# A change to a kernel

A Trainium2 kernel in raw Bass for eight cores. Each change is traced through the code before it is run; then its result is given, and at the end why.

## The inputs

From the reference program:

~~~python
D_MODEL = 1024
BATCH = 8
SEQ = 2048
DEPTH = 1
N_HEADS_A = 8
HEAD_DIM_A = 64
V_DIM_A = 2 * HEAD_DIM_A
QK_WIDTH = N_HEADS_A * 2 * HEAD_DIM_A
ATTN_WIDTH = N_HEADS_A * V_DIM_A
Q_BLOCK = 128
N_GROUPS_B = 8
CHUNK = 128
GMLP_WIDTH = 1024
GROUP_DIM_B = GMLP_WIDTH // N_GROUPS_B
N_BUCKETS = 32
MAX_DISTANCE = 128
D_FF = 2816
N_SUBLAYERS = 3
N_BRANCHES = 2
EPS = 1e-6
COL_Q = 0
COL_K = COL_Q + QK_WIDTH
COL_V = COL_K + QK_WIDTH
COL_U = COL_V + ATTN_WIDTH
COL_GV = COL_U + GMLP_WIDTH
COL_GATE = COL_GV + GMLP_WIDTH
IN_COLS = COL_GATE + N_BRANCHES * D_MODEL
kernel_name = "hybrid_diffattn_gmlp_macaron_adaln"
def setup_inputs(seed: int = 0) -> dict:
    key = jax.random.key(seed)
    ks = jax.random.split(key, 32)
    f32 = jnp.float32
    L, D = DEPTH, D_MODEL
    def nrm(k, shape, fan_in):
        return jax.random.normal(k, shape, f32) * (fan_in ** -0.5)
    def gain(k, shape):
        return 1.0 + 0.05 * jax.random.normal(k, shape, f32)
    return {
        "x": jax.random.normal(ks[0], (BATCH, SEQ, D), f32),
        "c": jax.random.normal(ks[1], (BATCH, D), f32),
        "w_ada": nrm(ks[2], (L, D, N_SUBLAYERS * 3 * D), D) * 0.5,
        "b_ada": 0.02 * jax.random.normal(ks[3], (L, N_SUBLAYERS * 3 * D), f32),
        "w_ffn1_gate": nrm(ks[4], (L, D, D_FF), D),
        "w_ffn1_up": nrm(ks[5], (L, D, D_FF), D),
        "w_ffn1_down": nrm(ks[6], (L, D_FF, D), D_FF),
        "w_in": nrm(ks[7], (L, D, IN_COLS), D),
        "q_norm_g": gain(ks[8], (L, HEAD_DIM_A)),
        "k_norm_g": gain(ks[9], (L, HEAD_DIM_A)),
        "lam_q1": 0.1 * jax.random.normal(ks[10], (L, HEAD_DIM_A), f32),
        "lam_k1": 0.1 * jax.random.normal(ks[11], (L, HEAD_DIM_A), f32),
        "lam_q2": 0.1 * jax.random.normal(ks[12], (L, HEAD_DIM_A), f32),
        "lam_k2": 0.1 * jax.random.normal(ks[13], (L, HEAD_DIM_A), f32),
        "subln_g": gain(ks[14], (L, V_DIM_A)),
        "rel_bias_table": 0.5 * jax.random.normal(ks[15], (N_BUCKETS, N_HEADS_A), f32),
        "gmlp_ln_g": gain(ks[16], (L, GMLP_WIDTH)),
        "gmlp_ln_b": 0.02 * jax.random.normal(ks[17], (L, GMLP_WIDTH), f32),
        "w_spatial": nrm(ks[18], (L, N_GROUPS_B, CHUNK, CHUNK), CHUNK),
        "b_spatial": 1.0 + 0.05 * jax.random.normal(ks[19], (L, N_GROUPS_B, CHUNK), f32),
        "w_a_proj": nrm(ks[20], (L, ATTN_WIDTH, D), ATTN_WIDTH),
        "w_b_proj": nrm(ks[21], (L, GMLP_WIDTH, D), GMLP_WIDTH),
        "w_o": nrm(ks[22], (L, D, D), D),
        "w_ffn2_gate": nrm(ks[23], (L, D, D_FF), D),
        "w_ffn2_up": nrm(ks[24], (L, D, D_FF), D),
        "w_ffn2_down": nrm(ks[25], (L, D_FF, D), D_FF),
    }
~~~

## The kernel

This version passes the check below. Parts that the changes do not touch are left out, as marked.

~~~python
import math
import numpy as np
from contextlib import ExitStack
import concourse.bass as bass
import concourse.mybir as mybir
from concourse.bass_utils import run_bass_kernel_spmd
F32 = mybir.dt.float32
BF16 = mybir.dt.bfloat16
U8 = mybir.dt.uint8
AF = mybir.ActivationFunctionType
ALU = mybir.AluOpType
D = 1024
S = 2048
DFF = 2816
NCH = 8
NT = 4
TB = 512
H = 8
EPS = 1e-6
COL_Q, COL_K, COL_V, COL_U, COL_GV, COL_GATE = 0, 1024, 2048, 3072, 4096, 5120
SLOT = 6144
NSLOT = 3
NFG = 11
LAM_INIT = 0.8 - 0.6 * math.exp(-0.3 * 0)
A_BADA = 0
A_GQ = 72
A_GK = 73
A_GSUB = 74
A_LAM = 75
A_ID = A_LAM + 256
A_GSB = A_ID + 128
NA = A_GSB + 128
B_TRI = 0
B_WST = 128
B_LNG = B_WST + 1024
B_LNB = B_LNG + 8
B_BS = B_LNB + 8
NB = B_BS + 1024
def _pk(W, c0, c1):
    n = c1 - c0
    return np.ascontiguousarray(W[:, c0:c1].reshape(8, 128, n).transpose(1, 0, 2).reshape(128, 8 * n))
Q_PLAN = {3: [("u", 0), ("b", 2), ("a", 0), ("a", 2)],
# ... lines 43 to 46 left out
def slice_list():
    order = [("ada", k) for k in range(18)] + [("ffn1", g) for g in range(NFG)]
    order += [(k, i) for k in ("u", "gv") for i in range(2)] + [("b", i) for i in range(4)]
    order += [("att", h) for h in range(H)] + [("a", i) for i in range(4)] + [("wo", i) for i in range(2)]
    return order + [("ffn2", g) for g in range(NFG)]
def slice_size(kind):
    return {"ada": 4096, "ffn1": 6144, "ffn2": 6144, "att": 3072}.get(kind, 4096)
def build_wblob(inp):
    w_ada = inp["w_ada"][0]
    w_in = inp["w_in"][0]
    parts = []
    for kind, i in slice_list():
        if kind == "ada":
            a = _pk(w_ada, 512 * i, 512 * i + 512)
        elif kind in ("ffn1", "ffn2"):
            if kind == "ffn1":
                Wg, Wu, Wd = inp["w_ffn1_gate"][0], inp["w_ffn1_up"][0], inp["w_ffn1_down"][0]
            else:
                Wg, Wu, Wd = inp["w_ffn2_gate"][0], inp["w_ffn2_up"][0], inp["w_ffn2_down"][0]
            wd = Wd[256 * i:256 * i + 256, :].reshape(2, 128, 1024).transpose(1, 0, 2).reshape(128, 2048)
            a = np.concatenate([_pk(Wg, 256 * i, 256 * i + 256), _pk(Wu, 256 * i, 256 * i + 256), wd], axis=1)
        elif kind == "att":
            a = np.concatenate([_pk(w_in, COL_Q + 128 * i, COL_Q + 128 * i + 128),
                                _pk(w_in, COL_K + 128 * i, COL_K + 128 * i + 128),
# ... lines 71 to 84 left out
        parts.append(a.astype(np.float32, copy=False))
    return np.ascontiguousarray(np.concatenate(parts, axis=1))
def rel_bucket_np(n):
    n = np.asarray(n)
    max_exact = 16
    nf = np.maximum(n, 1).astype(np.float32)
    large = max_exact + (np.log(nf / np.float32(max_exact)) / np.float32(math.log(128 / max_exact))
                         * np.float32(32 - max_exact)).astype(np.int32)
    large = np.minimum(large, 31)
    return np.where(n < max_exact, n, large)
def build_consts(inp):
    cA = np.zeros((128, NA), np.float32)
    cA[:, A_BADA:A_BADA + 72] = inp["b_ada"][0].reshape(72, 128).T
    cA[:, A_GQ] = np.tile(inp["q_norm_g"][0], 2)
    cA[:, A_GK] = np.tile(inp["k_norm_g"][0], 2)
# ... lines 100 to 119 left out
def slice_offsets():
    offs, o = {}, 0
    for key in slice_list():
        offs[key] = o
        o += slice_size(key[0])
    return offs, o
B_UNITS = [(i, T, dd) for i0 in (0, 2) for T in range(4) for i in (i0, i0 + 1) for dd in range(2)]
Q_ORDER = (7, 0, 6, 1, 5, 2, 4, 3)
UNITS = (("q", 3), ("k", 0), ("k", 1), ("k", 2), ("k", 3), ("q", 0), ("q", 2), ("q", 1))
UNIT_RANK = {("q", 3): 1, ("q", 0): 2, ("q", 2): 3, ("q", 1): 4, ("k", 0): 1, ("k", 1): 2, ("k", 2): 3, ("k", 3): 4}
MM_TURNS = (0, 8, 9, 16, 18, 24, 27, 32)
NRM_TURNS = (4, 14, 16, 22, 24, 29, 32, 36)
V_TURNS = (4, 14, 22, 29)
T0 = -20
LAG_T = 6
def attention_steps():
    return [(h, Qb, jp) for h in range(H) for Qb in Q_ORDER
            for jp in [Qb] + [Qb - 1] * (Qb > 0) + list(range(Qb - 1))]
def attention_fill():
    fill = {}
    first = {"nrm": [T0 + 2 * u + 3 for u in range(8)], "mm": [T0 + 2 * u for u in range(8)],
             "v": [T0 + 1 + 4 * u for u in range(4)]}
    later = {"nrm": NRM_TURNS, "mm": MM_TURNS, "v": V_TURNS}
    for kind in ("nrm", "mm", "v"):
        for h in range(H):
            for u, t in enumerate(later[kind] if h else first[kind]):
                fill.setdefault(36 * max(h - 1, 0) + t, []).append((kind, h, u))
    for n, t in enumerate(MM_TURNS):
        fill.setdefault(36 * (H - 1) + t, []).append(("ag", n, 0))
    return fill
def ring_table(order, banks):
    bank, before = {}, {}
    for n, key in enumerate(order):
        bank[key] = banks[n % len(banks)]
        before[key] = order[n - len(banks)] if n >= len(banks) else None
    return bank, before
def ffn1_steps():
    out = []
    for N in range(4):
# ... lines 159 to 165 left out
    out += [("ada", 4), ("ada", 5)]
    halves = [("D", i, p) for i in range(44) for p in range(2)]
    at = 0
    def down():
        nonlocal at
        key = halves[at]
        out.append(key)
        at += 1
        i, p = key[1:]
        if p == 1 and 7 <= i <= 40 and (i - 7) % 3 == 0:
            out.append(("ada", 6 + (i - 7) // 3))
        out.extend({(40, 1): [("sq", 4, 0, 8)], (41, 0): [("sum", 4), ("rs", 4)],
                    (42, 1): [("mod", 5, 0, 4)]}.get((i, p), []))
    down()
    down()
    for i in range(4, 44):
        out.append(("G", i, 0))
        down()
        if i < 8:
            down()
# ... lines 186 to 196 left out
def ffn2_steps():
    out = [("sq", 11, 0, 8), ("G", 0, 0), ("mod", 10, 0, 2), ("G", 0, 1), ("sum", 11), ("rs", 11), ("mod", 10, 2, 4)]
    after = {("G", 1, 0): [("mod", 10, 4, 6)], ("G", 1, 1): [("mod", 10, 6, 8)], ("G", 2, 0): [("mod", 11, 0, 3)],
             ("G", 2, 1): [("mod", 11, 3, 6)], ("D", 1, 1): [("mod", 11, 6, 8)]}
    for i in range(44):
        for p in range(2):
            for key in [("G", i + 1, p)] * (i < 43) + [("D", i, p)]:
                out += [key] + after.get(key, [])
    return out
def ffn_banks(steps):
    ring = []
    for key in steps:
        if key[0] == "D":
            ring += [("down", key[1], 4 * key[2] + d) for d in range(4)]
        elif key[0] in ("sum", "ada"):
            ring.append(key)
    return ring_table(ring, (4, 5, 6, 7))
def gmlp_steps():
    out = []
    after = {0: [("sq", 6, 0, 3)], 1: [("sq", 6, 3, 6)], 2: [("sq", 6, 6, 8), ("mod", 5, 4, 5)],
             3: [("mod", 5, 5, 6), ("sum", 6), ("rs", 6)], 4: [("mod", 5, 6, 7)],
             5: [("mod", 5, 7, 8), ("sq", 7, 0, 2)], 6: [("sq", 7, 2, 4)], 7: [("sq", 7, 4, 6)], 8: [("sq", 7, 6, 8)],
             9: [("sum", 7), ("rs", 7)], 11: [("mod", 7, 0, 1)], 12: [("mod", 7, 1, 2)],
             13: [("mod", 7, 2, 4), ("mask",)], 14: [("mod", 7, 4, 5)], 15: [("mod", 7, 5, 6)]}
# ... lines 221 to 252 left out
def last_steps(NS):
    out = []
    for n in range(8):
        out.append(("turn", NS + n))
        if n % 2 == 0:
            out.append(("ag", 8 + n // 2))
    for n in range(32):
        out.append(("ay", n))
        if 8 <= n < 28:
            out.append(("ag", n + 4))
    return out
def build_program():
# ... lines 265 to 267 left out
    NS = len(steps)
# ... lines 269 to 278 left out
    F_STEPS = (ffn1_steps(), ffn2_steps())
    G_STEPS = gmlp_steps()
    A_STEPS = last_steps(NS)
    fbank, fbefore = zip(*(ffn_banks(s) for s in F_STEPS))
    ubank, ubefore = ring_table([k for k in G_STEPS if k[0] in ("u", "b")], (0, 1))
    pbank, pbefore = ring_table(p_order, (6, 7))
    fixes = []
    nfix = 0
    for h, Qb, jp in steps:
        nfix += 2 if jp == Qb else 1 if jp == Qb - 1 else 0
        fixes.append(nfix)
    xT_d = nc.dram_tensor("xT", [D, S], F32, kind="ExternalInput").ap()
    cv_d = nc.dram_tensor("cv", [128, 8], F32, kind="ExternalInput").ap()
    cA_d = nc.dram_tensor("cA", [128, NA], F32, kind="ExternalInput").ap()
    cB_d = nc.dram_tensor("cB", [128, NB], F32, kind="ExternalInput").ap()
    cC_d = nc.dram_tensor("cC", [32, 264], F32, kind="ExternalInput").ap()
    wb_d = nc.dram_tensor("wblob", [128, WTOT], F32, kind="ExternalInput").ap()
    out_d = nc.dram_tensor("outT", [D, S], F32, kind="ExternalOutput").ap()
    scr_h = nc.dram_tensor("ebscr", [8, 384], BF16, kind="Internal")
    xs_d = nc.dram_tensor("xspill", [NT, 128, 8 * TB], F32, kind="Internal").ap()
    xT_v = xT_d.rearrange("(c p) t -> p c t", p=128)
    out_v = out_d.rearrange("(c p) t -> p c t", p=128)
    with ExitStack() as st:
        def sem(name):
            return st.enter_context(nc.semaphore(name))
        ARENA = 212000
        arena = st.enter_context(nc.sbuf_tensor("arena", [128, ARENA], U8))
        psum = st.enter_context(nc.psum_tensor("psum", [128, 8, 512], F32))
        def view(off, dtype, n):
            nb = n * (4 if dtype == F32 else 2)
            assert off % 4 == 0 and off + nb <= ARENA, (off, nb)
            return arena[:, off:off + nb].bitcast(dtype)
        class Room:
            def __init__(self, at, end):
                self.at, self.end = at, end
            def take(self, dtype, n):
                v = view(self.at, dtype, n)
                self.at += ((n * (4 if dtype == F32 else 2) + 3) // 4) * 4
                assert self.at <= self.end, (self.at, self.end)
                return v
        X_OFF, H_OFF, W_OFF = 0, 65536, 98304
        C_OFF = W_OFF + 36864
        P_OFF = C_OFF + 9216
        U_OFF = P_OFF + 32768
        xb = [view(X_OFF + T * 16384, F32, 8 * TB).rearrange("p (c t) -> p c t", c=8) for T in range(NT)]
        hb = [view(H_OFF + T * 8192, BF16, 8 * TB).rearrange("p (c t) -> p c t", c=8) for T in range(NT)]
        def h_tok(kc, t0, n):
            return hb[t0 // TB][:, kc, t0 % TB:t0 % TB + n]
# ... lines 327 to 329 left out
        ada_w = [view((H_OFF if k < 4 else P_OFF) + 8192 * (k % 4), BF16, 4096) for k in range(18)]
        q_place = {key: (s, n) for s, keys in Q_PLAN.items() for n, key in enumerate(keys)}
        room = Room(C_OFF, P_OFF)
        cA = room.take(F32, NA)
        modT = room.take(F32, 72)
        der = room.take(F32, 48)
        cvs = room.take(F32, 8)
        sc_bf = room.take(BF16, 8)
        ones_b = room.take(BF16, 128)
        bo_b = room.take(BF16, 128)
        idb = room.take(BF16, 128)
        gsb = room.take(F32, 128)
        EB2 = room.take(BF16, 2048).rearrange("p (h q) -> p h q", h=8)
        lamw = room.take(F32, 16)
        gqk = room.take(F32, 1)
        half_neg = room.take(F32, 1)
        room = Room(U_OFF + 24576, ARENA)
        cC = room.take(F32, 264)
        ebrow = room.take(BF16, 384)
        lamtmp = room.take(F32, 128)
        lv = cA[:, A_LAM:A_LAM + 256]
        neg_lam = lamw[:, 4:5]
        gq = cA[:, A_GQ:A_GQ + 1]
        gk = cA[:, A_GK:A_GK + 1]
        g1h = der[:, 40:48]
        class FfnRoom:
            def __init__(self, at):
                r = Room(at, at + 32768)
                self.sq = [r.take(BF16, TB) for _ in range(8)]
                self.tmp = [r.take(F32, TB) for _ in range(2)]
                self.rs = [r.take(F32, TB) for _ in range(4)]
                self.sg = [r.take(F32, TB) for _ in range(2)]
                self.hid = [r.take(BF16, 2 * TB).rearrange("p (j t) -> p j t", j=2) for _ in range(4)]
        fr = [FfnRoom(U_OFF), FfnRoom(P_OFF)]
        norm_room = [fr[0], fr[0], fr[1]]
        norm_sh = [modT[:, 0:8], modT[:, 24:32], modT[:, 48:56]]
        norm_sc = [der[:, 0:8], der[:, 16:24], der[:, 24:32]]
        ffn_hg = [der[:, 8:16], der[:, 32:40]]
        bufA = view(P_OFF, BF16, 8 * S).rearrange("p (c t) -> p c t", c=8)
        gu = bufA
        mbuf = view(U_OFF, BF16, 8 * S).rearrange("p (c t) -> p c t", c=8)
        tbr = [view(U_OFF + 32768, F32, TB), view(W_OFF + 32768, F32, TB), view(W_OFF + 34816, F32, TB)]
        room = Room(X_OFF, X_OFF + 32768)
        cBs = room.take(F32, NB)
# ... lines 374 to 383 left out
        room = Room(X_OFF, H_OFF)
        qTs = [room.take(BF16, S) for _ in range(2)]
        kTs = [room.take(BF16, S) for _ in range(2)]
        VW = 130
# ... lines 388 to 396 left out
        room.at = max(room.at, X_OFF + 49280)
# ... lines 398 to 400 left out
        room = Room(t_end, H_OFF)
# ... lines 402 to 406 left out
        s_adaw = [sem("ada_slot_loaded%d" % i) for i in range(8)]
# ... lines 408 to 410 left out
        s_set = sem("constants_set")
        s_lam = sem("lambda_steps")
        s_lexp = sem("lambda_exps")
        s_silc = sem("silu_of_c")
        s_ebm = sem("bias_row_mm")
        s_ebx = sem("bias_row_exp")
        s_ebw = sem("bias_row_stored")
        s_eb = sem("bias_tile_loaded")
        s_ada = sem("ada_mm")
        s_mod = sem("mod_added")
        s_der = sem("mod_derived")
        s_sq = sem("norm_squares")
        s_sum = sem("norm_sums")
        s_ln = sem("norm_logs")
        s_rs = sem("norm_rs")
        s_nt = sem("first_norm_scaled")
        s_h1 = sem("first_h_written")
        s_nx = sem("norm_scaled")
        s_h = sem("h_written")
# ... lines 430 to 492 left out
        def q_loaded(key):
            slot, n = q_place[key]
            return s_wq[slot], 16 * (n + 1)
        def q_slot(key):
            return qslot[q_place[key][0]]
        def f_slot(f, g):
            return (g + 2 * f) % 3
        def f_loaded(f, g):
            return s_wf[f_slot(f, g)], 16 * ((0, (4, 4, 3)[f_slot(f, g)])[f] + g // 3 + 1)
        def w8(ap, n):
            return ap.rearrange("p (k n) -> p k n", k=n)
        def norm_index(N):
            return N - 4 if N < 6 else N - 5
        def h_ready(T):
            return (s_h6, 8) if T == 2 else (s_h, 8 * norm_index(4 + T) + 8)
        def qk_done(n):
            h, u = divmod(n, 8)
            what, T = UNITS[u]
            return (s_qn if what == "q" else s_kn), 4 * h + UNIT_RANK[UNITS[u]]
        def sp_program(sp):
            sp.dma_start(out=cA[:], in_=cA_d).then_inc(s_const, 16)
            sp.dma_start(out=cvs[:], in_=cv_d).then_inc(s_const, 16)
            sp.dma_start(out=cC[0:32, :], in_=cC_d).then_inc(s_const, 16)
            sp.wait_ge(s_ebx, 1)
            sp.dma_start(out=scr_h.ap(), in_=ebrow[0:8, :]).then_inc(s_ebw, 16)
            sp.wait_ge(s_ebw, 16)
            sp.wait_ge(s_adaw[5], 16)
            for k in range(128):
                sp.dma_start(out=EB2[k:k + 1, :, :],
                             in_=bass.AP(scr_h, 127 - k, [[0, 1], [384, 8], [1, 256]])).then_inc(s_eb, 16)
            for T in range(NT):
                sp.wait_ge(s_res[0], 8 * (40 + T) + 8)
                sp.dma_start(out=xs_d[T], in_=view(X_OFF + T * 16384, F32, 8 * TB)).then_inc(s_xs[T], 16)
            sp.wait_ge(s_nx, 16)
            sp.wait_ge(s_sq, 48)
            sp.wait_ge(s_xs[0], 16)
            sp.wait_ge(s_xs[1], 16)
            sp.dma_start(out=cBs[:], in_=cB_d).then_inc(s_cB, 16)
            sp.wait_ge(s_a, 64)
            sp.wait_ge(s_my, 8)
            for T in range(NT):
                sp.wait_ge(s_xs[T], 16)
                if T == 3:
                    sp.wait_ge(s_m, 32)
                sp.dma_start(out=view(X_OFF + T * 16384, F32, 8 * TB), in_=xs_d[T]).then_inc(s_xr[T], 16)
            for T in range(NT):
                for d in range(NCH):
                    sp.wait_ge(s_res[1], 8 * (40 + T) + d + 1)
                    sp.dma_start(out=out_v[:, d, T * TB:(T + 1) * TB], in_=xb[T][:, d, :]).then_inc(s_out, 16)
            sp.wait_ge(s_out, 16 * 32)
        def pool_x(pool, T):
            pool.dma_start(out=xb[T], in_=xT_v[:, :, T * TB:(T + 1) * TB]).then_inc(s_x[T], 16)
        def pool_ada(pool, k):
            if k >= 8:
                pool.wait_ge(s_ada, k - 3)
            pool.dma_start(out=ada_w[k][:], in_=wb_d[:, offs[("ada", k)]:offs[("ada", k)] + 4096]).then_inc(s_adaw[k % 8], 16)
        def pool_ffn(pool, f, g):
            o = offs[(("ffn1", "ffn2")[f], g)]
            sl, sm = fslot[f_slot(f, g)], s_wf[f_slot(f, g)]
            if (f, g) == (0, 0):
                pool.dma_start(out=sl[:, 0:4096], in_=wb_d[:, o:o + 4096]).then_inc(sm, 16)
                return
            if g >= 3:
                pool.wait_ge(s_down[f], 32 * (g - 2))
            pool.dma_start(out=sl[:], in_=wb_d[:, o:o + 6144]).then_inc(sm, 16)
        def pool_q(pool, key):
            n = slice_size(key[0])
            pool.dma_start(out=q_slot(key)[:, 0:n], in_=wb_d[:, offs[key]:offs[key] + n]).then_inc(q_loaded(key)[0], 16)
        def pool_norm(pool, N):
            k, T = divmod(N, 4)
            ro = norm_room[k]
            pool.wait_ge(s_rs, N + 1)
            for c in range(NCH):
                n = 8 * norm_index(N) + c
                if n >= 2:
                    pool.wait_ge(s_h, n - 1)
                pool.tensor_tensor(ro.tmp[n % 2][:], xb[T][:, c, :], ro.rs[N % 4][:], ALU.mult).then_inc(s_nx, 1)
        def pool_ln(pool, tt):
            sta = stb[tt % 3]
            pool.wait_ge(s_ba, tt + 1)
            if tt == 0:
                pool.wait_ge(s_set, 6)
            if tt >= 3:
                pool.wait_ge(s_vn, tt - 2)
            pool.tensor_scalar(sta[:, 14:15], sta[:, 13:14], EPS, None, ALU.add).then_inc(s_le, 1)
            pool.wait_ge(s_le, tt + 1)
            pool.tensor_tensor(sta[:, 15:16], sta[:, 14:15], half_neg[:, 0:1], ALU.pow).then_inc(s_lr, 1)
            pool.wait_ge(s_lr, tt + 1)
            pool.tensor_scalar(sta[:, 16:17], sta[:, 12:13], sta[:, 15:16], -1.0, ALU.mult, ALU.mult).then_inc(s_lb, 1)
        def pool_turn(pool, t):
            if t >= 0 and t % 36 == 0 and 2 <= t // 36 + 2 < H:
# ... lines 584 to 598 left out
        def pool_program(pool):
# ... lines 600 to 604 left out
            o = offs[("ffn1", 0)]
            pool.dma_start(out=fslot[0][:, 4096:6144], in_=wb_d[:, o + 4096:o + 6144]).then_inc(s_wd0, 16)
            pool_ada(pool, 4)
            pool_ada(pool, 5)
            pool_ffn(pool, 0, 1)
            pool_ada(pool, 6)
            pool_ffn(pool, 0, 2)
            pool_ada(pool, 7)
            for g in range(3, NFG):
                pool_ffn(pool, 0, g)
                pool_ada(pool, g + 5)
            pool_ada(pool, 16)
            pool_ada(pool, 17)
            pool.wait_ge(s_down[0], 32 * 9)
            pool_q(pool, ("u", 0))
            pool.wait_ge(s_down[0], 32 * 10)
            pool_q(pool, ("u", 1))
            pool_norm(pool, 4)
            pool_norm(pool, 5)
            pool.wait_ge(s_down[0], 32 * 11)
            pool_q(pool, ("gv", 0))
            pool_q(pool, ("gv", 1))
# ... lines 627 to 675 left out
        def pe_norm(pe, N, bank):
            ro = norm_room[N // 4]
            for c in range(NCH):
                pe.wait_ge(s_sq, 8 * N + c + 1)
                mm = pe.matmul(psum[:, bank, :], ones_b[:], ro.sq[c][:], start=(c == 0), stop=(c == NCH - 1))
            mm.then_inc(s_sum, 1)
        def pe_ring_free(pe, f, key):
# ... lines 683 to 690 left out
            elif old[0] == "ada":
                pe.wait_ge(s_mod, old[1] + 1)
            else:
                pe.wait_ge(s_ln, old[1] + 1)
        def pe_ada(pe, k):
            key = ("ada", k)
            w = w8(ada_w[k][:], 8)
            bank = fbank[0][key]
            pe.wait_ge(s_adaw[k % 8], 16 * (k // 8 + 1))
            if k == 0:
                pe.wait_ge(s_silc, 1)
            pe_ring_free(pe, 0, key)
            for sub in range(4):
                for kc in range(NCH):
                    mm = pe.matmul(psum[:, bank, sub:sub + 1], w[:, kc, sub * 128:(sub + 1) * 128],
                                   sc_bf[:, kc:kc + 1], start=(kc == 0), stop=(kc == NCH - 1))
            mm.then_inc(s_ada, 1)
        def pe_gate_up(pe, f, i, j):
            g, T = divmod(i, 4)
# ... lines 710 to 745 left out
        def pe_ffn(pe, f):
            for key in F_STEPS[f]:
                if key[0] == "sum":
                    pe_ring_free(pe, f, key)
                    pe_norm(pe, key[1], fbank[f][key])
                elif key[0] == "ada":
                    pe_ada(pe, key[1])
                elif key[0] == "G":
                    pe_gate_up(pe, f, key[1], key[2])
                elif key[0] == "D":
                    pe_down(pe, f, key[1], key[2])
        def pe_ubank_free(pe, key):
            old = ubefore[key]
            if old is None:
                pe.wait_ge(s_silu[0], 88)
            elif old[0] == "u":
                pe.wait_ge(s_u, old[1] + 1)
            else:
                pe.wait_ge(s_mb, old[1] + 1)
# ... lines 765 to 866 left out
        def pe_a_gate(pe, n, bank):
            i, T, dd = n // 8, (n % 8) // 2, n % 2
            if n % 8 == 0:
                pe.wait_ge(*q_loaded(("a", i)))
            wg = w8(q_slot(("a", i))[:, 2048:4096], 8)
            for kc in range(NCH):
                mm = pe.matmul(psum[:, bank, :], wg[:, kc, dd * 128:(dd + 1) * 128], hb[T][:, kc, :],
                               start=(kc == 0), stop=(kc == NCH - 1))
            mm.then_inc(s_ga, 1)
# ... lines 876 to 926 left out
        def pe_values(pe, s):
# ... lines 928 to 937 left out
            for sub in range(2):
                if diag and s > 0:
                    pe.wait_ge(s_od, 2 * block_of[s - 1] + sub + 1)
                for jj in range(2):
                    if diag and jj > sub:
# ... lines 943 to 1012 left out
        def pe_program(pe):
            pe.wait_ge(s_const, 48)
            pe.matmul(psum[0:8, 7, 0:256], cC[0:32, 0:8], cC[0:32, 8:264], start=True, stop=True).then_inc(s_ebm, 1)
            pe.wait_ge(s_set, 3)
            pe_ffn(pe, 0)
            pe_gmlp(pe)
            for t in range(NS):
                pe_turn(pe, t)
            pe_last(pe)
            pe_out(pe)
            pe_ffn(pe, 1)
        def act_squares(act, N, cs):
# ... lines 1025 to 1028 left out
                    act.wait_ge(s_x[T], 16)
                elif k == 1:
                    act.wait_ge(s_res[0], 8 * (40 + T) + 8)
                else:
                    act.wait_ge(s_xo, 8 * T + 8)
                    if T == 0:
                        act.wait_ge(s_ya, 32)
                if N > 0:
                    act.wait_ge(s_sum, N)
            for c in cs:
                act.activation(ro.sq[c][:], xb[T][:, c, :], AF.Square).then_inc(s_sq, 1)
        def act_rs(act, N, bank):
            ro = norm_room[N // 4]
            rs = ro.rs[N % 4]
            act.wait_ge(s_sum, N + 1)
            if 4 <= N < 8:
                act.wait_ge(s_nt, 8 * (N - 3))
            act.activation(rs[:], psum[:, bank, :], AF.Ln, bias=EPS, scale=1.0 / D).then_inc(s_ln, 1)
            act.wait_ge(s_ln, N + 1)
            act.activation(rs[:], rs[:], AF.Exp, scale=-0.5).then_inc(s_rs, 1)
        def act_norm(act, N, c0, c1):
            k, T = divmod(N, 4)
            ro, sc, sh = norm_room[k], norm_sc[k], norm_sh[k]
            if c0 == 0:
                act.wait_ge(s_der, (1, 3, 5)[k])
                act.wait_ge(s_mod, (4, 12, 18)[k])
                if k == 1:
                    act.wait_ge(s_up[0], 2 * (40 + T) + 2)
# ... lines 1057 to 1063 left out
        def act_h(act, T, half):
            ro, sh = norm_room[0], norm_sh[0]
            act.wait_ge(s_der, 1)
            act.wait_ge(s_ada, 4)
            for c in range(4 * half, 4 * half + 4):
                n = 8 * T + c
                act.wait_ge(s_nt, n + 1)
                act.activation(hb[T][:, c, :], ro.tmp[n % 2][:], AF.Identity, bias=sh[:, c:c + 1]).then_inc(s_h1, 1)
        def act_ffn(act, f):
            for key in F_STEPS[f]:
                if key[0] == "sq":
                    act_squares(act, key[1], range(*(key[2:] or (0, 8))))
                elif key[0] == "mod":
                    act_norm(act, *key[1:])
                elif key[0] == "rs":
                    act_rs(act, key[1], fbank[f][("sum", key[1])])
                elif key[0] == "nt":
                    act_h(act, key[1], key[2])
                elif key[0] == "G":
                    n = 2 * key[1] + key[2]
                    act.wait_ge(s_gate[f], n + 1)
                    if n >= 2:
                        act.wait_ge(s_hid[f], n - 1)
                    act.activation(fr[f].sg[key[2]][:], psum[:, key[2], :], AF.Silu).then_inc(s_silu[f], 1)
        def act_gmlp(act):
            act.wait_ge(s_ada, 18)
            for key in G_STEPS:
                if key[0] == "u":
                    n = key[1]
                    T, c = divmod(n, 8)
                    act.wait_ge(s_um, n + 1)
                    act.activation(gu[:, c, T * TB:(T + 1) * TB], psum[:, ubank[("u", n)], :], AF.Gelu).then_inc(s_u, 1)
                elif key[0] == "mod":
                    act_norm(act, *key[1:])
                elif key[0] == "sq":
                    act_squares(act, key[1], range(*key[2:]))
                elif key[0] == "rs":
                    act_rs(act, key[1], key[1])
                elif key[0] == "gv":
                    tt, half = key[1:]
                    n = 2 * tt + half
                    act.wait_ge(s_gvm, n + 1)
                    if tt == 0:
                        act.wait_ge(s_cB, 16)
                    if half == 0 and tt >= 2:
                        act.wait_ge(s_vn, tt - 1)
                        act.wait_ge(s_ba, tt - 1)
                    act.activation(gfb[tt % 2][:, half * 512:(half + 1) * 512], psum[:, 4 + half, :],
                                   AF.Gelu).then_inc(s_gv, 1)
                elif key[0] == "nv":
                    tt = key[1]
                    sta = stb[tt % 3]
                    act.wait_ge(s_lb, tt + 1)
                    act.wait_ge(s_gv, 2 * tt + 2)
                    if tt >= 3:
                        act.wait_ge(s_f, 2 * (tt - 2))
                    act.activation(vnb[tt % 3][:], gfb[tt % 2][:], AF.Identity, bias=sta[:, 16:17],
                                   scale=sta[:, 15:16]).then_inc(s_vn, 1)
                elif key[0] == "b":
                    n = key[1]
                    act.wait_ge(s_gb, n + 1)
                    if n >= 3:
                        act.wait_ge(s_mb, n - 2)
                    act.activation(tbr[n % 3][:], psum[:, 2 + n % 2, :], AF.Tanh, scale=0.5).then_inc(s_tb, 1)
                elif key[0] == "turn":
                    if key[1] == T0:
                        act.wait_ge(s_gu, 32)
                        act.wait_ge(s_f, 32)
                    act_turn(act, key[1])
# ... lines 1133 to 1170 left out
        def act_last(act):
            for n in range(8):
                act_turn(act, NS + n)
            for n in range(8):
                act.wait_ge(s_agc, n + 1)
                act.activation(tgr[n][:], tgr[n][:], AF.Tanh, scale=0.5).then_inc(s_tg, 1)
            for key in A_STEPS:
                if key[0] == "ag":
                    n = key[1]
                    act.wait_ge(s_ga, n + 1)
                    if n >= 12:
                        act.wait_ge(s_my, n - 3)
                    elif n == 8:
                        act.wait_ge(s_qn, 32)
                        act.wait_ge(s_kn, 32)
                        act.wait_ge(s_pst, 64)
                    act.activation(tga[n % 4][:], psum[:, n % 4, :], AF.Tanh, scale=0.5).then_inc(s_tg, 1)
        def act_out(act):
            for T in range(NT):
                if T > 0:
                    act_rs(act, 7 + T, 0)
                if T < 3:
                    act_squares(act, 8 + T, range(8))
                if 0 < T < 3:
                    act_norm(act, 7 + T, 0, 8)
        def act_program(act):
            act.wait_ge(s_const, 48)
            act.activation(sc_bf[:], cvs[:], AF.Silu).then_inc(s_silc, 1)
            act.wait_ge(s_lam, 4)
            act.activation(lamw[:, 2:4], lamw[:, 0:2], AF.Exp).then_inc(s_lexp, 1)
            act.wait_ge(s_ebm, 1)
            act.wait_ge(s_set, 3)
            act.activation(ebrow[0:8, 127:383], psum[0:8, 7, 0:256], AF.Exp).then_inc(s_ebx, 1)
            act_ffn(act, 0)
            act_gmlp(act)
            for t in range(NS):
                act_turn(act, t)
            act_last(act)
            act_out(act)
            act_ffn(act, 1)
        def dve_mod(dve, k):
            dve.wait_ge(s_ada, k + 1)
            dve.tensor_tensor(modT[:, 4 * k:4 * k + 4], psum[:, fbank[0][("ada", k)], 0:4],
                              cA[:, A_BADA + 4 * k:A_BADA + 4 * k + 4], ALU.add).then_inc(s_mod, 1)
            if k == 3:
                dve.wait_ge(s_mod, 4)
                dve.tensor_scalar(der[:, 0:8], modT[:, 8:16], 1.0, None, ALU.add).then_inc(s_der, 1)
            elif k == 5:
                dve.wait_ge(s_mod, 6)
                dve.tensor_scalar(der[:, 8:16], modT[:, 16:24], 0.5, None, ALU.mult).then_inc(s_der, 1)
            elif k == 11:
                dve.wait_ge(s_mod, 12)
                dve.tensor_scalar(der[:, 16:24], modT[:, 32:40], 1.0, None, ALU.add).then_inc(s_der, 1)
                dve.tensor_scalar(der[:, 40:48], modT[:, 40:48], 0.5, None, ALU.mult).then_inc(s_der, 1)
            elif k == 17:
                dve.wait_ge(s_mod, 18)
                dve.tensor_scalar(der[:, 24:32], modT[:, 56:64], 1.0, None, ALU.add).then_inc(s_der, 1)
                dve.tensor_scalar(der[:, 32:40], modT[:, 64:72], 0.5, None, ALU.mult).then_inc(s_der, 1)
        def dve_first_norm(dve, T, half):
            ro, sc = norm_room[0], norm_sc[0]
            dve.wait_ge(s_rs, T + 1)
            dve.wait_ge(s_der, 1)
            for c in range(4 * half, 4 * half + 4):
                n = 8 * T + c
                if n >= 2:
                    dve.wait_ge(s_h1, n - 1)
                dve.scalar_tensor_tensor(ro.tmp[n % 2][:], xb[T][:, c, :], sc[:, c:c + 1], ro.rs[T][:],
                                         ALU.mult, ALU.mult).then_inc(s_nt, 1)
        def dve_hid(dve, f, i, j):
            ro = fr[f]
            n = 2 * i + j
            dve.wait_ge(s_silu[f], n + 1)
            dve.wait_ge(s_up[f], n + 1)
            if f == 0 and n == 0:
                dve.wait_ge(s_ebw, 16)
            if i >= 4 and j == 0:
                dve.wait_ge(s_down[f], 8 * (i - 3))
            dve.tensor_tensor(ro.hid[i % 4][:, j, :], ro.sg[j][:], psum[:, 2 + j, :], ALU.mult).then_inc(s_hid[f], 1)
        def dve_residual(dve, f, i, part):
            T = i % 4
            if f == 0 and i < 4 and part == 0:
                dve.wait_ge(s_x[T], 16)
                dve.wait_ge(s_der, 2)
            for d in range(4 * part, 4 * part + 4):
                dve.wait_ge(s_down[f], 8 * i + d + 1)
                if i >= 4 and d == 0:
                    dve.wait_ge(s_res[f], 8 * (i - 3))
                dve.scalar_tensor_tensor(xb[T][:, d, :], psum[:, fbank[f][("down", i, d)], :], ffn_hg[f][:, d:d + 1],
                                         xb[T][:, d, :], ALU.mult, ALU.add).then_inc(s_res[f], 1)
        def dve_ffn(dve, f):
            for key in F_STEPS[f]:
                if key[0] == "ada":
                    dve_mod(dve, key[1])
                elif key[0] == "nt":
                    dve_first_norm(dve, key[1], key[2])
                elif key[0] == "G":
                    dve_hid(dve, f, key[1], key[2])
                elif key[0] == "D":
                    dve_residual(dve, f, key[1], key[2])
        def dve_spatial(dve, tt):
            for fi in range(2):
                n = 2 * tt + fi
                dve.wait_ge(s_f, n + 1)
                if n >= 2:
                    dve.wait_ge(s_gu, n - 1)
                for gg in range(4):
                    g = 4 * fi + gg
                    dve.scalar_tensor_tensor(tmpb[fi][:, gg * 128:(gg + 1) * 128],
                                             psum[:, 6 + fi, gg * 128:(gg + 1) * 128], lng_c[:, g:g + 1],
                                             bs_bc[:, g * 128:(g + 1) * 128], ALU.mult, ALU.add).then_inc(s_fs, 1)
                dve.wait_ge(s_fs, 4 * (n + 1))
                dve.wait_ge(s_u, 8 * (tt // 4) + 8)
                part = gu[:, 4 * fi:4 * fi + 4, tt * 128:(tt + 1) * 128]
                dve.tensor_tensor(part, part, tmpb[fi][:].rearrange("p (g t) -> p g t", g=4),
                                  ALU.mult).then_inc(s_gu, 1)
        def dve_norm6(dve):
            ro, sc, sh = norm_room[1], norm_sc[1], norm_sh[1]
# ... lines 1288 to 1290 left out
            for c in range(NCH + 1):
                if c < NCH:
# ... lines 1293 to 1296 left out
                    dve.scalar_tensor_tensor(ro.sg[c % 2][:], xb[2][:, c, :], sc[:, c:c + 1], ro.rs[2][:],
                                             ALU.mult, ALU.mult).then_inc(s_n6, 1)
                if c >= 1:
                    dve.wait_ge(s_n6, c)
                    dve.tensor_scalar(hb[2][:, c - 1, :], ro.sg[(c - 1) % 2][:], sh[:, c - 1:c], None,
                                      ALU.add).then_inc(s_h6, 1)
        def dve_gmlp(dve):
            for key in G_STEPS:
                if key == ("rs", 6):
                    dve_norm6(dve)
                elif key[0] == "mask":
                    dve.wait_ge(s_cB, 16)
                    for g in range(8):
                        dve.tensor_tensor(wTm[:, g, :], wst[:, g, :], tri, ALU.mult).then_inc(s_wm, 1)
                elif key[0] == "bsm":
                    for half in range(2):
                        dve.wait_ge(s_bsm, half + 1)
                        for gg in range(4):
                            g = 4 * half + gg
                            part = bs_bc[:, g * 128:(g + 1) * 128]
                            dve.scalar_tensor_tensor(part, psum[:, 6 + half, gg * 128:(gg + 1) * 128],
                                                     lnb_c[:, g:g + 1], part, ALU.mult, ALU.add).then_inc(s_bg, 1)
                    dve.wait_ge(s_bg, 8)
                elif key[0] == "gv":
# ... lines 1321 to 1332 left out
                elif key[0] == "b":
# ... lines 1334 to 1340 left out
                    dve.scalar_tensor_tensor(mbuf[:, 2 * i + dd, T * TB:(T + 1) * TB], tbr[n % 3][:], 1.0,
                                             psum[:, ubank[("b", n)], :], ALU.add, ALU.mult).then_inc(s_mb, 1)
                elif key[0] == "turn":
                    if key[1] == T0:
# ... lines 1345 to 1353 left out
        def dve_bias(dve, s):
            h, Qb, jp = steps[s]
            if Qb - jp > 1:
                return
            dve.wait_ge(s_E, s + 1)
            for c0, w0, wd in ((0, 0, 256), (256, 0, 128)) if jp == Qb else ((256, 128, 128),):
                a = EB2[:, h, w0:w0 + wd]
                bias = bass.AP(a.tensor, a.offset, [list(a.ap[0]), [0, 2], list(a.ap[1])])
                part = Eb[s % 4][:, :, c0:c0 + wd]
                dve.tensor_tensor(part, part, bias, ALU.mult).then_inc(s_fix, 1)
        def dve_block(dve, q):
            rc = rcb[q % 4]
# ... lines 1366 to 1380 left out
        def dve_turn(dve, t):
# ... lines 1382 to 1406 left out
            for kind, h, u in fill.get(t - 2, []):
                if kind == "nrm" and UNITS[u][0] == "k":
                    n = 8 * h + u
                    T = UNITS[u][1]
# ... lines 1411 to 1415 left out
                elif kind == "nrm":
                    n = 8 * h + u
                    T = UNITS[u][1]
# ... lines 1419 to 1453 left out
        def dve_last(dve):
            for key in A_STEPS:
                if key[0] == "turn":
                    dve_turn(dve, key[1])
                elif key[0] == "ay":
# ... lines 1459 to 1466 left out
                    dve.scalar_tensor_tensor(tya[n % 2][:], gate[:], 1.0, psum[:, 4 + n % 2, :],
                                             ALU.add, ALU.mult).then_inc(s_my, 1)
                    dve.wait_ge(s_my, n + 1)
                    dve.tensor_tensor(part, tya[n % 2][:], part, ALU.add).then_inc(s_m, 1)
        def dve_out(dve):
            for n in range(32):
                T, d = divmod(n, 8)
                dve.wait_ge(s_o, n + 1)
                if d == 0:
                    dve.wait_ge(s_xr[T], 16)
                dve.scalar_tensor_tensor(xb[T][:, d, :], psum[:, 4 + n % 4, :], g1h[:, d:d + 1], xb[T][:, d, :],
                                         ALU.mult, ALU.add).then_inc(s_xo, 1)
        def dve_program(dve):
            dve.memset(ones_b[:], 1.0).then_inc(s_set, 1)
# ... lines 1481 to 1489 left out
            dve.tensor_scalar(gsb[:], cA[:, A_GSB:A_GSB + 128], 1.0 - LAM_INIT, None, ALU.mult)
            dve.tensor_tensor(lamtmp[:, 0:64], lv[:, 0:64], lv[:, 64:128], ALU.mult).then_inc(s_lam, 1)
            dve.tensor_tensor(lamtmp[:, 64:128], lv[:, 128:192], lv[:, 192:256], ALU.mult).then_inc(s_lam, 1)
            dve.wait_ge(s_lam, 2)
            dve.reduce_sum(lamw[:, 0:1], lamtmp[:, 0:64], mybir.AxisListType.X).then_inc(s_lam, 1)
# ... lines 1495 to 1513 left out
_CACHE = {}
def kernel(**inp):
    x = np.asarray(inp["x"], np.float32)
    c = np.asarray(inp["c"], np.float32)
    inp = {k: np.asarray(v) for k, v in inp.items()}
    wblob = build_wblob(inp)
    cA, cB, cC = build_consts(inp)
    if "nc" not in _CACHE:
        _CACHE["nc"] = build_program()
    nc = _CACHE["nc"]
    in_maps = []
    for b in range(8):
        in_maps.append({"xT": np.ascontiguousarray(x[b].T), "cv": np.ascontiguousarray(c[b].reshape(8, 128).T),
                        "cA": cA, "cB": cB, "cC": cC, "wblob": wblob})
    res = run_bass_kernel_spmd(nc, in_maps, core_ids=list(range(8)))
    out = np.stack([np.asarray(res.results[b]["outT"]).T for b in range(8)])
    return np.ascontiguousarray(out.astype(np.float32))
~~~

## The check

Each version is built for the chip and then run in the instruction-level simulator with its race detector on. The run must end, and the outputs must be finite and agree with the reference within bounds. A version can fail by a data race, a semaphore race, a deadlock, NaN or inf, wrong values, a read of memory that it has not written, or a refusal by the build. The simulator fills memory that was never written with NaN and refuses most reads of bytes that still belong to an earlier tile.

## Change 1, to the kernel above

~~~diff
--- before.py
+++ after.py
@@ -58,6 +58,8 @@
     for kind, i in slice_list():
         if kind == "ada":
             a = _pk(w_ada, 512 * i, 512 * i + 512)
+            if i >= 6:
+                a = w_ada[:, 512 * i:512 * i + 512].reshape(1024, 4, 128).transpose(2, 1, 0).reshape(128, 4096)
         elif kind in ("ffn1", "ffn2"):
             if kind == "ffn1":
                 Wg, Wu, Wd = inp["w_ffn1_gate"][0], inp["w_ffn1_up"][0], inp["w_ffn1_down"][0]
@@ -172,8 +174,9 @@
         out.append(key)
         at += 1
         i, p = key[1:]
-        if p == 1 and 7 <= i <= 40 and (i - 7) % 3 == 0:
-            out.append(("ada", 6 + (i - 7) // 3))
+        n = 2 * (i - 6) + p
+        if 0 <= n < 66 and (n + 1) * 48 // 66 > n * 48 // 66:
+            out.append(("adv", 6 + n * 48 // 66 // 4, n * 48 // 66 % 4))
         out.extend({(40, 1): [("sq", 4, 0, 8)], (41, 0): [("sum", 4), ("rs", 4)],
                     (42, 1): [("mod", 5, 0, 4)]}.get((i, p), []))
     down()
@@ -289,6 +292,7 @@
         fixes.append(nfix)
     xT_d = nc.dram_tensor("xT", [D, S], F32, kind="ExternalInput").ap()
     cv_d = nc.dram_tensor("cv", [128, 8], F32, kind="ExternalInput").ap()
+    cr_d = nc.dram_tensor("cr", [128, D], F32, kind="ExternalInput").ap()
     cA_d = nc.dram_tensor("cA", [128, NA], F32, kind="ExternalInput").ap()
     cB_d = nc.dram_tensor("cB", [128, NB], F32, kind="ExternalInput").ap()
     cC_d = nc.dram_tensor("cC", [32, 264], F32, kind="ExternalInput").ap()
@@ -343,6 +347,7 @@
         lamw = room.take(F32, 16)
         gqk = room.take(F32, 1)
         half_neg = room.take(F32, 1)
+        adacc = room.take(F32, 4)
         room = Room(U_OFF + 24576, ARENA)
         cC = room.take(F32, 264)
         ebrow = room.take(BF16, 384)
@@ -361,6 +366,9 @@
                 self.sg = [r.take(F32, TB) for _ in range(2)]
                 self.hid = [r.take(BF16, 2 * TB).rearrange("p (j t) -> p j t", j=2) for _ in range(4)]
         fr = [FfnRoom(U_OFF), FfnRoom(P_OFF)]
+        crow_f = view(U_OFF + 8192, F32, D)
+        crow = view(U_OFF + 6144, BF16, D)
+        adj = view(U_OFF, F32, D)
         norm_room = [fr[0], fr[0], fr[1]]
         norm_sh = [modT[:, 0:8], modT[:, 24:32], modT[:, 48:56]]
         norm_sc = [der[:, 0:8], der[:, 16:24], der[:, 24:32]]
@@ -417,6 +425,9 @@
         s_ebw = sem("bias_row_stored")
         s_eb = sem("bias_tile_loaded")
         s_ada = sem("ada_mm")
+        s_cr = sem("c_row_loaded")
+        s_crow = sem("silu_of_c_row")
+        s_adv = sem("ada_row_sums")
         s_mod = sem("mod_added")
         s_der = sem("mod_derived")
         s_sq = sem("norm_squares")
@@ -513,6 +524,8 @@
             sp.dma_start(out=cA[:], in_=cA_d).then_inc(s_const, 16)
             sp.dma_start(out=cvs[:], in_=cv_d).then_inc(s_const, 16)
             sp.dma_start(out=cC[0:32, :], in_=cC_d).then_inc(s_const, 16)
+            sp.wait_ge(s_h1, 32)
+            sp.dma_start(out=crow_f[:], in_=cr_d).then_inc(s_cr, 16)
             sp.wait_ge(s_ebx, 1)
             sp.dma_start(out=scr_h.ap(), in_=ebrow[0:8, :]).then_inc(s_ebw, 16)
             sp.wait_ge(s_ebw, 16)
@@ -543,7 +556,9 @@
         def pool_x(pool, T):
             pool.dma_start(out=xb[T], in_=xT_v[:, :, T * TB:(T + 1) * TB]).then_inc(s_x[T], 16)
         def pool_ada(pool, k):
-            if k >= 8:
+            if k >= 10:
+                pool.wait_ge(s_mod, k - 3)
+            elif k >= 8:
                 pool.wait_ge(s_ada, k - 3)
             pool.dma_start(out=ada_w[k][:], in_=wb_d[:, offs[("ada", k)]:offs[("ada", k)] + 4096]).then_inc(s_adaw[k % 8], 16)
         def pool_ffn(pool, f, g):
@@ -611,10 +626,11 @@
             pool_ffn(pool, 0, 2)
             pool_ada(pool, 7)
             for g in range(3, NFG):
+                pool_ada(pool, g + 5)
+                if g == NFG - 1:
+                    pool_ada(pool, 16)
+                    pool_ada(pool, 17)
                 pool_ffn(pool, 0, g)
-                pool_ada(pool, g + 5)
-            pool_ada(pool, 16)
-            pool_ada(pool, 17)
             pool.wait_ge(s_down[0], 32 * 9)
             pool_q(pool, ("u", 0))
             pool.wait_ge(s_down[0], 32 * 10)
@@ -1035,6 +1051,8 @@
                         act.wait_ge(s_ya, 32)
                 if N > 0:
                     act.wait_ge(s_sum, N)
+                if N == 4:
+                    act.wait_ge(s_mod, 18)
             for c in cs:
                 act.activation(ro.sq[c][:], xb[T][:, c, :], AF.Square).then_inc(s_sq, 1)
         def act_rs(act, N, bank):
@@ -1079,6 +1097,9 @@
                     act_rs(act, key[1], fbank[f][("sum", key[1])])
                 elif key[0] == "nt":
                     act_h(act, key[1], key[2])
+                elif key == ("adv", 6, 0):
+                    act.wait_ge(s_cr, 16)
+                    act.activation(crow[:], crow_f[:], AF.Silu).then_inc(s_crow, 1)
                 elif key[0] == "G":
                     n = 2 * key[1] + key[2]
                     act.wait_ge(s_gate[f], n + 1)
@@ -1086,7 +1107,7 @@
                         act.wait_ge(s_hid[f], n - 1)
                     act.activation(fr[f].sg[key[2]][:], psum[:, key[2], :], AF.Silu).then_inc(s_silu[f], 1)
         def act_gmlp(act):
-            act.wait_ge(s_ada, 18)
+            act.wait_ge(s_mod, 18)
             for key in G_STEPS:
                 if key[0] == "u":
                     n = key[1]
@@ -1208,9 +1229,25 @@
             act_last(act)
             act_out(act)
             act_ffn(act, 1)
+        def dve_ada(dve, k, sub):
+            n = 4 * (k - 6) + sub
+            if n == 0:
+                dve.wait_ge(s_crow, 1)
+            else:
+                dve.wait_ge(s_adv, n)
+            if sub == 0:
+                dve.wait_ge(s_adaw[k % 8], 16 * (k // 8 + 1))
+                dve.wait_ge(s_mod, k)
+            dve.scalar_tensor_tensor(adj[:], ada_w[k][:, sub * D:(sub + 1) * D], 1.0, crow[:], ALU.mult, ALU.mult,
+                                     accum_out=adacc[:, sub:sub + 1]).then_inc(s_adv, 1)
+            if sub == 3:
+                dve.wait_ge(s_adv, n + 1)
+                dve_mod(dve, k)
         def dve_mod(dve, k):
-            dve.wait_ge(s_ada, k + 1)
-            dve.tensor_tensor(modT[:, 4 * k:4 * k + 4], psum[:, fbank[0][("ada", k)], 0:4],
+            if k < 6:
+                dve.wait_ge(s_ada, k + 1)
+            sums = psum[:, fbank[0][("ada", k)], 0:4] if k < 6 else adacc[:]
+            dve.tensor_tensor(modT[:, 4 * k:4 * k + 4], sums,
                               cA[:, A_BADA + 4 * k:A_BADA + 4 * k + 4], ALU.add).then_inc(s_mod, 1)
             if k == 3:
                 dve.wait_ge(s_mod, 4)
@@ -1261,6 +1298,8 @@
             for key in F_STEPS[f]:
                 if key[0] == "ada":
                     dve_mod(dve, key[1])
+                elif key[0] == "adv":
+                    dve_ada(dve, key[1], key[2])
                 elif key[0] == "nt":
                     dve_first_norm(dve, key[1], key[2])
                 elif key[0] == "G":
@@ -1524,6 +1563,7 @@
     in_maps = []
     for b in range(8):
         in_maps.append({"xT": np.ascontiguousarray(x[b].T), "cv": np.ascontiguousarray(c[b].reshape(8, 128).T),
+                        "cr": np.ascontiguousarray(np.broadcast_to(c[b], (128, D))),
                         "cA": cA, "cB": cB, "cC": cC, "wblob": wblob})
     res = run_bass_kernel_spmd(nc, in_maps, core_ids=list(range(8)))
     out = np.stack([np.asarray(res.results[b]["outT"]).T for b in range(8)])
~~~

### Trace

1. Hunks in order:
 - `build_wblob`: ada slices i>=6 become [128, 4 sub, 1024 k].
 - `ffn1_steps`: one ("ada",k) per third block becomes 48 ("adv",k,sub) steps.
 - New DRAM input `cr`.
 - `adacc`, 4 floats in the C room.
 - `crow_f` at U_OFF+8192, `crow` at U_OFF+6144, `adj` at U_OFF.
 - Semaphores s_cr, s_crow, s_adv.
 - SP: `sp.wait_ge(s_h1, 32)` and the `cr` load, ahead of `sp.wait_ge(s_ebx, 1)`.
 - `pool_ada`: k>=10 waits s_mod.
 - Pool order: ada before ffn.
 - ACT: `act_squares` N==4 and `act_gmlp` wait s_mod 18; the `crow` Silu.
 - DVE: `dve_ada`, and `dve_mod` split by k. Host: the `cr` map.

2. Layout. `reshape(1024, 4, 128).transpose(2, 1, 0)` puts W[k, 512i+128sub+p] at partition p, column 1024·sub+k. `dve_ada` reads `[sub*D:(sub+1)*D]`, multiplies by silu(c)[k] and sums over k. This lands in adacc[p,sub], then modT column 4k+sub, which matches the old PSUM layout of `sums`. The values are right.

3. Step count. n = 2(i-6)+p, 0..65. At n=0, 48//66=0, so nothing is emitted. At n=1, 96//66=1, so index 0 gives ("adv",6,0). At n=43, 44·48//66=32, index 31 gives ("adv",13,3) at D(27,1). At n=65, index 47 gives ("adv",17,3) at D(38,1). All 48 are emitted once, in order. `ffn_banks` ignores "adv", and PE handles only "ada" 0..5, so the ring is consistent and s_ada ends at 6.

4. Space in C: 2348+288+192+32+16+3·256+512+4096+64+4+4 = 8324, plus 16 = 8340, against 9216. It fits.

5. Aliases in fr[0]: sq is 0..8191, tmp 8192..12287, rs 12288..20479, sg 20480..24575, hid 24576 on. So `crow_f` is tmp[0..1], `crow` is sq[6..7] and `adj` is sq[0..3]. Could the `cr` load overwrite a live tmp? s_h1 at 32 means that ACT has read every first-norm tmp, itself ordered after DVE's write by s_nt. Closed by `sp.wait_ge(s_h1, 32)`.

6. Could `crow` or `adj` meet PE still reading sq of norm 3? ACT's `act_rs` for N=3 waits s_sum 4 before the scaled rows that lead to s_h1 32; s_cr follows that, and s_crow orders DVE. On the far side, `act_squares` N==4 waits s_mod 18, and tmp is rewritten by `pool_norm` only after s_rs 5, later still. These reuses are ordered.

7. DVE inside `dve_ada`: `adj` is rewritten each step under `s_adv >= n`; adacc is rewritten for the next k only after `s_mod >= k`; the add reads adacc after `s_adv >= n+1`. The Trainium skill warns that the DVE drain does not make a same-engine read safe without a semaphore, and these waits meet that. Two bf16 SBUF inputs, an fp32 output and an fp32 accumulator, all starting at partition 0, are ordinary operands.

8. Pool slots. k=8 replaces k=4 after s_ada 5; k=9 replaces k=5 after s_ada 6; k=10 replaces k=6 after s_mod 7; k=17 replaces k=13 after s_mod 14. Each is the right count. s_adaw targets: k=16 waits 48 on index 0, the third load of that semaphore.

9. Can the new Pool order stall? At g=5, ada 10 needs s_mod 7, reached at D(8,1), while slice 5 is first needed by G 20. At g=10, ada 17 needs s_mod 14, reached at D(27,1), while slice 10 serves G 40. ada 13 (g=8) sits behind ffn 7, which needs s_down 160, so D 19; its first adv is near D 25. ada 15 sits behind ffn 9, which needs s_down 224, so D 27, and its adv is near D 31. No cycle here.

10. `act_gmlp` waits s_mod 18 in place of s_ada 18. gu overlays the P_OFF slots, and s_mod 18 follows the last DVE read of `ada_w`. Closed.

11. SP order. SP waits in order, so `dma_start(out=scr_h.ap(), in_=ebrow...)`, whose completion is s_ebw, now cannot issue until s_h1 reaches 32. Who needs s_ebw? `dve_hid`: `if f == 0 and n == 0: dve.wait_ge(s_ebw, 16)`, because hid overlays cC and ebrow at U_OFF+24576. So DVE stops at ("G",0,0) until all 32 h rows are written. Those rows need s_nt 32, which comes from DVE's own `dve_first_norm` for T=0..3. The question is whether ("nt",3,·) precedes ("G",0,0) in DVE's step list.

12. Lines 159 to 165, holding nt and G 0..3, are left out. The printed rest narrows the matter. G 0..3 all come before the printed `down()` calls, since the loop is `for i in range(4, 44)`. The nt steps come after ada 3 because s_der 1 needs s_mod 4. Each nt step is split into halves of four chunks, as G is split into two parts. ada 4 and 5 come after that region, and the D steps later still, so the work that halves of nt can be interleaved with is G. With G(T) following the norm of T, ("G",0,0) stands before ("nt",3,·).

13. Under that order: DVE at n=0 waits s_ebw 16; SP waits s_h1 32; ACT cannot get past the rows of the tiles scaled so far, as `act_h` waits `s_nt >= n+1`; the missing s_nt sits behind DVE's wait. It is a closed ring of three engines, on every schedule. In the old order SP needed only s_ebx, which ACT gives before `act_ffn`, so there was no ring.

14. If instead every nt step preceded the first G, SP's wait would be met and only delay s_ebw. That reading gives the halves no purpose, so it is the less likely one.

15. Weighing: slots, counts, aliases, layout and space close on printed lines. The one open place is `sp.wait_ge(s_h1, 32)` ahead of the ebrow store that `dve_hid` n=0 depends on. The forecast is a deadlock of DVE, SP and ACT early in the first FFN, with the left-out order of nt and G as the remaining doubt.

Verdict before the run: it deadlocks (chance of passing: 27 in 100).

### Result

The version deadlocked.

~~~text
DeadlockException: Deadlock detected!
simulate(): machine quiescent with 5 timeline(s) still parked — deadlock:
  Core 0: SP waits for ACT, ACT waits for DVE, DVE waits for SP.
  Core 0: SP is stuck at I-24162 (EventSemaphore, just before kernel.py:528): first_h_written (Sem142) is 12 and must be >= 32. ACT I-15441 (Activation, kernel.py:1089) would add 1, but comes 1 instruction after I-15440, where ACT is stuck; 19 more instructions would add to it.
  Core 0: ACT is stuck at I-15440 (EventSemaphore, just before kernel.py:1089): first_norm_scaled (Sem141) is 12 and must be >= 13. DVE I-18414 (TensorScalarPtr, kernel.py:1274) would add 1, but comes 5 instructions after I-18409, where DVE is stuck; 19 more instructions would add to it.
  Core 0: DVE is stuck at I-18409 (EventSemaphore, just before kernel.py:1285): bias_row_stored (Sem129) is 0 and must be >= 16. SP I-24165 (DMACopy, kernel.py:530) would add 16, but comes 3 instructions after I-24162, where SP is stuck.
  Core 0: PE is stuck at I-304 (EventSemaphore, just before kernel.py:740): first_h_written (Sem142) is 12 and must be >= 13. ACT I-15441 (Activation, kernel.py:1089) would add 1, but comes 1 instruction after I-15440, where ACT is stuck; 19 more instructions would add to it.
  Core 0: PL is stuck at I-23818 (EventSemaphore, just before kernel.py:563): ada_mm (Sem131) is 4 and must be >= 5. PE I-460 (Matmult, kernel.py:721) would add 1, but comes 156 instructions after I-304, where PE is stuck; 1 more instruction would add to it.
~~~

## Trying a fix

Steps 11 to 13 found it: first_h_written is SP's 12 of 32, first_norm_scaled ACT's 12 of 13, bias_row_stored DVE's 0 of 16. PE and Pool park behind them. The repair must issue the ebrow store before SP's s_h1 wait.

~~~diff
--- before.py
+++ after.py
@@ -525,9 +525,9 @@
             sp.dma_start(out=cvs[:], in_=cv_d).then_inc(s_const, 16)
             sp.dma_start(out=cC[0:32, :], in_=cC_d).then_inc(s_const, 16)
-            sp.wait_ge(s_h1, 32)
-            sp.dma_start(out=crow_f[:], in_=cr_d).then_inc(s_cr, 16)
             sp.wait_ge(s_ebx, 1)
             sp.dma_start(out=scr_h.ap(), in_=ebrow[0:8, :]).then_inc(s_ebw, 16)
             sp.wait_ge(s_ebw, 16)
+            sp.wait_ge(s_h1, 32)
+            sp.dma_start(out=crow_f[:], in_=cr_d).then_inc(s_cr, 16)
             sp.wait_ge(s_adaw[5], 16)
             for k in range(128):
~~~

The ebrow store needs only s_ebx, so DVE passes s_ebw and the first norms reach s_h1 32. ACT first needs s_cr at D(6,1), after its 32 rows. The EB2 loads now wait for s_h1 but serve attention later. No count or space changes. The row sums, `accum_out` and Pool's new slot waits have not run yet, so a hidden fault there, or a dependence in left-out lines, is the remaining risk. Chance of passing: 85 in 100.

The patched version passed the check.

The pass confirms that the ebrow store, issued before SP's wait for s_h1, frees DVE, and that with the row sums and Pool's new waits the run ends in the simulator with outputs within the bounds; the patched version was not run on a chip. It cures the fault and keeps all of the change. The EB2 loads still stand behind s_h1 at 32, a wait which they do not themselves need.

## Why change 1 failed

The rule comes from the code: one engine's program runs in order, so a wait holds everything behind it on that engine, and a wait whose producers need something behind it never ends. Before the change the store waited only for s_ebx, which ACT gives ahead of `act_ffn`. A chip would hang too (not run); the Trainium skill's page on hangs names unsatisfiable semaphore waits as a usual cause.

The trace in hindsight. The forecast was right. Step 11 decided it by asking who needs s_ebw, and step 13 named the ring. Step 12 rested on the left-out part of `ffn1_steps` and argued the order from its shape. The message settles that doubt and step 14's: ("G",0,0) stands after the first half of tile 1's norm, with more nt work right behind it, so it comes well before ("nt",3,·). The patched version keeps the slots, aliases, counts and Pool order of steps 2 to 10, which the simulator accepts.

To carry over. When a wait is added in the middle of an engine's in-order program, list every later increment on that engine, find who waits for each, and check that the new wait's producers do not depend on anything behind one of those waits, directly or, as ACT does here through DVE, by way of another engine.
